# A change to a kernel

A Trainium2 kernel in raw Bass. Each change is traced through the code before it is run; then its result is given, and at the end why.

## The inputs

From the reference program:

~~~python
D_MODEL = 2048
BATCH = 1
SEQ = 256
DEPTH = 2
POOL_WIDTH = D_MODEL // 2
POOL_WINDOWS = (2, 4, 8, 16)
POOL_GROUP = POOL_WIDTH // len(POOL_WINDOWS)
HEAD_DIM = 128
N_HEADS = (D_MODEL - POOL_WIDTH) // HEAD_DIM
N_KV = 2
GROUP_SIZE = N_HEADS // N_KV
ATT_WIDTH = N_HEADS * HEAD_DIM
KV_WIDTH = N_KV * HEAD_DIM
CMP_LEN = 32
CMP_STRIDE = 16
SLC_LEN = 64
SLC_TOPK = 16
WIN = 512
Q_BLOCK = 128
SLC_Q_CHUNK = 32
D_FF = -(-8 * D_MODEL // (3 * 256)) * 256
IN_COLS = POOL_WIDTH + ATT_WIDTH + 6 * KV_WIDTH + 3 * N_HEADS
NORM_EPS = 1e-6
NEG_INF = -1e30
FORCE_BONUS = 1e3
kernel_name = "hymba_pool_nsa_alibi_adaln_block"
_drawn_inputs = setup_inputs
def setup_inputs(seed: int = 0) -> dict:
    key = jax.random.key(seed)
    ks = jax.random.split(key, 17)
    f32 = jnp.float32
    nrm = lambda k, shape, s: jax.random.normal(k, shape, f32) * s
    L = DEPTH
    return {
        "x": nrm(ks[0], (BATCH, SEQ, D_MODEL), 1.0),
        "c": nrm(ks[1], (BATCH, D_MODEL), 1.0),
        "w_ada": nrm(ks[2], (L, D_MODEL, 6 * D_MODEL), 0.5 * D_MODEL ** -0.5),
        "b_ada": nrm(ks[3], (L, 6 * D_MODEL), 0.02),
        "norm_g": 1.0 + nrm(ks[4], (L, 2, D_MODEL), 0.05),
        "w_in": nrm(ks[5], (L, D_MODEL, IN_COLS), D_MODEL ** -0.5),
        "q_gain": 1.0 + nrm(ks[6], (L, HEAD_DIM), 0.05),
        "k_gain": 1.0 + nrm(ks[7], (L, 3, HEAD_DIM), 0.05),
        "pe_cmp": nrm(ks[8], (L, 2, CMP_LEN, HEAD_DIM), 0.5),
        "w_cmp1": nrm(ks[9], (L, 2, CMP_LEN * HEAD_DIM, HEAD_DIM), (CMP_LEN * HEAD_DIM) ** -0.5),
        "w_cmp2": nrm(ks[10], (L, 2, HEAD_DIM, HEAD_DIM), HEAD_DIM ** -0.5),
        "w_pool": nrm(ks[11], (L, len(POOL_WINDOWS), POOL_GROUP, POOL_GROUP), POOL_GROUP ** -0.5),
        "pool_scale": 1.0 + nrm(ks[12], (L, POOL_WIDTH), 0.05),
        "w_out": nrm(ks[13], (L, D_MODEL, D_MODEL), D_MODEL ** -0.5),
        "w_gate_up": nrm(ks[14], (L, D_MODEL, 2 * D_FF), D_MODEL ** -0.5),
        "w_down": nrm(ks[15], (L, D_FF, D_MODEL), D_FF ** -0.5),
    }
def setup_inputs(seed=0):
    import zlib
    import numpy as np
    out = dict(_drawn_inputs(seed))
    spreads = {}
    factors = {'q_gain': 8.0, 'k_gain': 8.0, 'pool_scale': 4.175}
    for name, (base, spread) in spreads.items():
        noise = np.random.default_rng([zlib.crc32(name.encode()), seed]).standard_normal(out[name].shape)
        drawn = base * np.exp(spread * noise) if base else spread * noise
        out[name] = __import__('jax').numpy.asarray(drawn.astype(out[name].dtype))
    for name, factor in factors.items():
        out[name] = (out[name] * factor).astype(out[name].dtype)
    return out
~~~

## The kernel

This version passes the check below. Parts that the changes do not touch are left out, as marked.

~~~python
from collections import namedtuple
from contextlib import ExitStack
import numpy as np
import concourse.bass as bass
from concourse import mybir
ALU = mybir.AluOpType
ACT = mybir.ActivationFunctionType
F32 = mybir.dt.float32
F32R = mybir.dt.float32r
I32 = mybir.dt.int32
X = mybir.AxisListType.X
P = 128
D, T, DEPTH = 2048, 256, 2
TOKS = T // P
KT = D // P
POOL, HEADS, KV, DH = 1024, 8, 2, 128
REP = HEADS // KV
POOL_WINDOWS = (2, 4, 8, 16)
PG = POOL // len(POOL_WINDOWS)
CMP_LEN, CMP_STRIDE = 32, 16
# ... lines 21 to 30 left out
T_U0, T_POOL, T_PASS2, T_MLP = 26, (32, 37), 44, 52
# ... lines 32 to 41 left out
TILES = T_MLP + PARTS * PART_TILES + LAST_TILES
# ... lines 43 to 57 left out
NSTEP = 16
# ... lines 59 to 77 left out
S_USE = ordered(
    [(0, 0, "kv"), (13, 0, "logits"), (15, MID, "gates turned"), (28, MID, "q 1")]
    + [(STEP_PERIODS[n], SIDE, f"scores {n}") for n in range(NSTEP)]
    + [(STEP_PERIODS[4 * u + 4], MID, f"cmp probs {u}") for u in range(4)]
    + [(POOLED_AT[i], MID, f"pooled {i}") for i in range(4)])
M_USE = ordered(
    [(0, 0, "kv"), (14, 0, "hidden"), (24, SIDE, "hidden turned"), (25, MID, "cmp out"),
     (27, MID, "cmp scores 0"), (29, MID, "cmp scores 1")]
    + [(GATE_AT[n], MID, f"gate {n}") for n in range(2)])
A_USE = ordered(
# ... lines 88 to 90 left out
    + [(STEP_PERIODS[n + 1], SIDE, f"probs {n}") for n in range(NSTEP)]
    + [(MIX_AT[i], MID, f"mix {i}") for i in range(4)]
    + [(50 + j, 0, f"norm2 {j}") for j in range(0, 8, 2)])
B_USE = ordered(
    [(-9 + j, 0, f"norm1 {j}") for j in range(1, 8, 2)]
    + [(11, SIDE, "kv 0"), (14, SIDE, "kv 1"), (16, SIDE, "kv 2"), (24, SIDE, "q 0")]
    + [(STEP_PERIODS[4 * u + 2], SIDE, f"heads {u}") for u in range(4)]
    + [(50 + j, 0, f"norm2 {j}") for j in range(1, 8, 2)])
A_MLP, B_MLP = len(A_USE), len(B_USE)
# ... lines 100 to 104 left out
ADA_K = D // 2
# ... lines 106 to 115 left out
def ada_order():
    return [AdaHalf(g.layer, g.vec, g.first + f, a, i, a * g.n + f)
            for i, g in enumerate(ADA_GROUPS) for a in range(2) for f in range(g.n)]
ADA_GROUPS = ada_groups()
ADA = ada_order()
GROUP = 8
# ... lines 122 to 130 stand in the diff
    mlp = T_MLP + PART_TILES
    stages = [(0, ROOM[0], 12), (0, {t: 2 for t in range(T_MLP + 7, mlp)}, 4),
              (0, {t: 1 + ((t - mlp) % 3 == 2 or t - mlp in (3, 6)) for t in range(mlp, TILES - 1)}, 16),
              (1, ROOM[1], 4),
              (1, {T_MLP + j: 2 - (j >= 7 and j % 2) for j in range(3, PART_TILES)}, 4)]
    sums, q = {}, FIRST_HALVES
    for layer, room, groups in stages:
        end = q + groups * GROUP
        for t in sorted(room):
            n = min(room[t], end - q)
            if n:
                sums[layer, t] = range(q, q + n)
            q += n
        assert q == end, "no room"
# ... lines 145 to 168 stand in the diff
        if q == FIRST_HALVES - 1:
            last = {s: (0, b) for s, (_, b) in last.items()}
    return out
# ... lines 172 to 177 stand in the diff
SCALE_GROUPS = [g for g in ADA_GROUPS if g.vec in (SC1, SC2)]
GATE_GROUPS = [g for g in ADA_GROUPS if g.vec in (G1, G2)]
CV = {"pool_scale": 0, "q_gain": 8, "k_gain": 9, "pe": 12}
CV_N = 76
NV_GAIN = 6 * KT * DEPTH
# ... lines 183 to 187 left out
def constants():
# ... lines 189 to 195 left out
    cmp = k[:, K_CMP:K_SEEN].reshape(P, KV, TOKS, REP, NC)
    for g in range(KV):
        for q in range(TOKS):
            for r in range(REP):
# ... lines 200 to 206 left out
def pool_matrices():
    out = np.zeros((P, len(POOL_WINDOWS), 3 * P), np.float32)
    t = np.arange(T)
    for i, w in enumerate(POOL_WINDOWS):
        count = np.minimum(t + 1, w)
# ... lines 212 to 218 left out
        self.layer = self.part = None
# ... lines 220 to 226 left out
    def __init__(self, sem, per_layer, per_part=0, start=0):
        self.sem, self.per_layer, self.per_part, self.start = sem, per_layer, per_part, start
    def at(self, here, n):
        return here.value(n + self.start, self.per_layer, self.per_part)
class Bank:
    def __init__(self, tile, full, free):
        self.tile, self.full, self.free = tile, full, free
def build(nc, x_in, x_turned, stream, w_ada, vec, vec_all, c_row, const, gate_row, out):
    ctx = ExitStack()
    with ctx:
        def sb(name, shape, dt=F32):
            return ctx.enter_context(nc.sbuf_tensor(name, shape, dt))
        def count(name, per_layer=0, per_part=0, start=0):
            return Count(ctx.enter_context(nc.semaphore(name)), per_layer, per_part, start)
# ... lines 241 to 246 left out
        ada = [sb(f"ada{s}", [P, ADA_K]) for s in range(ADA_RING)]
# ... lines 248 to 254 left out
        bufb = sb("bufb", [P, 2, 512])
        uc = sb("uc", [P, 1024])
        kT = sb("kT", [P, 2, KV, T])
        val = sb("val", [P, TOKS, 2, KV * DH])
# ... lines 259 to 261 left out
        pcT = sb("pcT", [NC, REP * P])
        kcT = sb("kcT", [P, KV, 16])
        vcmp = sb("vcmp", [NC, KV, DH])
        hid = sb("hid", [P, 2, BLK])
        pc = sb("pc", [P, KV, TOKS * REP, NC])
# ... lines 267 to 269 left out
        ss, ss_win = sb("ss", [P, TOKS, 4]), sb("ss_win", [P, TOKS, 4])
        root, root_err = sb("root", [P, 8]), sb("root_err", [P, 8])
        m8, f8 = sb("m8", [P, 8]), sb("f8", [P, 8])
        nmax, sums, fac = sb("nmax", [P, 2, 2]), sb("sums", [P, 2, 2]), sb("fac", [P, 2, 2])
        ada_buf = [a[:] for a in ada]
        ada_buf += [qT[:, tok].rearrange("p h t -> p (h t)") for tok in range(TOKS)]
# ... lines 276 to 281 stand in the diff
        ps = [ctx.enter_context(nc.psum_tensor(f"ps{b}", [P, 512], F32)) for b in range(8)]
        a_uses, b_uses = A_MLP + PARTS * 3 + 2, B_MLP + PARTS * 3 + 2
        bank_s = Bank(ps[4], count("s_full", len(S_USE)), count("s_free", len(S_USE), 0, 1))
        bank_m = Bank(ps[7], count("m_full", len(M_USE)), count("m_free", len(M_USE), 0, 1))
        bank_a = Bank(ps[5], count("a_full", a_uses, 3), count("a_free", a_uses, 3, 1))
        bank_b = Bank(ps[6], count("b_full", b_uses, 3), count("b_free", b_uses, 3, 1))
        raw_landed = [count(f"raw_landed{s}", 4 * TILES, 4 * PART_TILES) for s in range(4)]
        raw_free = [count(f"raw_free{s}", TILES // 4, PART_TILES // 4) for s in range(4)]
# ... lines 290 to 296 stand in the diff
        lo_ready = count("lo_ready", HALVES, PART_HALVES)
        gemm_done = count("gemm_done", 2 * HALVES, 2 * PART_HALVES, 8)
        chunk_free = [count(f"chunk_free{b}", CHUNKS // 2, PART_CHUNKS // 2, 1) for b in range(4)]
        stage_ready = count("stage_ready", STAGES)
        rs_ready, norm_staged = count("rs_ready"), count("norm_staged", 16)
# ... lines 302 to 311 left out
        ada_summed = count("ada_summed")
# ... lines 313 to 316 left out
        exped, fac_ready, p_ready = count("exped", NSTEP), count("fac_ready", NSTEP), count("p_ready", NSTEP)
# ... lines 318 to 325 left out
        gate_part = (bufb[0:KT, 0, 0:P], pooledT[0:KT, 0, 0:P])
        def gate_last(layer, n):
            return max(q for q, h in enumerate(ADA) if (h.layer, h.vec) == (layer, (G1, G2)[n]))
# ... lines 329 to 335 left out
        def step_of(n):
            u = n // REP
# ... lines 338 to 341 left out
        def _(sp):
            sp.dma_start(nv[:], vec_all).then_inc(nv_landed.sem, 16)
            sp.dma_start(x[:].rearrange("p q d -> p (q d)"), x_turned).then_inc(turned_landed.sem, 16)
            sp.dma_start(k_sb[:], const).then_inc(first_landed.sem, 16)
            flat = stream.rearrange("l t p c -> (l t) p c")
            def load(n):
                s, cols = n % 4, tile_cols(n % TILES)
                if n in RAW_AFTER:
                    sp.wait_ge(ada_summed.sem, RAW_AFTER[n])
# ... lines 351 to 356 left out
                sp.dma_start(raw[s][:, 0:cols], flat[n, :, 0:cols]).then_inc(raw_landed[s].sem, 16)
            def spread_gate(layer, n):
# ... lines 359 to 361 left out
                if i == 0:
                    sp.wait_ge(ada_summed.sem, GATE_FREE)
# ... lines 364 to 369 left out
            for layer in range(DEPTH):
                for t in range(TILES):
                    if t not in DIRECT and layer * TILES + t + 4 < DEPTH * TILES:
                        load(layer * TILES + t + 4)
                    for d in FREED_LATE.get(t, ()):
# ... lines 375 to 387 left out
        def _(pool):
            for q, (s, _, before) in enumerate(ADA_SLOT[:FIRST_HALVES]):
                if before is not None:
                    pool.wait_ge(ada_summed.sem, before + 1)
                pool.dma_start(ada_buf[s], w_ada[q]).then_inc(ada_first[s].sem, 16)
            def load_ada(q):
                s, _, before = ADA_SLOT[q]
                if before is not None:
                    pool.wait_ge(ada_summed.sem, before + 1)
                pool.dma_start(ada_buf[s], w_ada[q]).then_inc(ada_landed[s].sem, 16)
            here = Place()
            for q in range(FIRST_HALVES, FIRST_HALVES + len(FIRST_RING)):
                load_ada(q)
            for layer in range(DEPTH):
                here.layer = layer
                for t in range(TILES):
# ... lines 404 to 422 stand in the diff
            def chunk(c):
                out = []
                for tok in range(TOKS):
                    b = chunk_bank(c, tok)
                    out.append((ps[b], chunk_free[b].sem, chunk_free[b].at(here, c // 2)))
                return out
            def window_chunk():
                return [(bank.tile, bank.free.sem, bank.free.at(here, uses["kv"]))
                        for bank, uses in ((bank_s, S_USE), (bank_m, M_USE))]
            def block_of(t, banks, rows, first, last, a, tok, within=None):
# ... lines 433 to 436 left out
                for k in range(2):
                    if k == 1 and within is not None:
# ... lines 439 to 442 left out
                    end = last and a == 1 and k == 1
# ... lines 444 to 452 left out
            def tile(t, banks, rows, first, last, between=None):
                for a in range(2):
                    split_ready(t, a)
                    for tok in range(TOKS):
                        block_of(t, banks, rows, first, last, a, tok)
                    if a == 0 and between is not None:
# ... lines 459 to 589 left out
            def stage_turn(bank, use, st, tok, n, stage=None):
                stage = bufb[:, tok] if stage is None else stage
                pe.wait_ge(bank.free.sem, bank.free.at(here, use))
                if st is not None:
                    pe.wait_ge(stage_ready.sem, stage_ready.at(here, st + 1))
# ... lines 595 to 610 left out
            def gate_logits():
                loaded(T_GL)
                pe.wait_ge(bank_s.free.sem, bank_s.free.at(here, S_USE["logits"]))
# ... lines 614 to 619 left out
                mm.then_inc(bank_s.full.sem, 1)
            def gates_turn():
                pe.wait_ge(bank_s.free.sem, bank_s.free.at(here, S_USE["gates turned"]))
# ... lines 623 to 625 left out
                mm.then_inc(bank_s.full.sem, 1)
# ... lines 627 to 659 left out
            def kcmp_turn():
                pe.wait_ge(bank_a.free.sem, bank_a.free.at(here, A_USE["kcmp"]))
                pe.wait_ge(stage_ready.sem, stage_ready.at(here, ST_KCMP + 1))
# ... lines 663 to 665 left out
            def cmp_scores(g):
                pe.wait_ge(bank_m.free.sem, bank_m.free.at(here, M_USE[f"cmp scores {g}"]))
                pe.wait_ge(bank_a.free.sem, bank_a.free.at(here, A_USE["kcmp"] + 1))
                pe.wait_ge(bank_a.free.sem, bank_a.free.at(here, A_USE[f"q {g}"] + 1))
                if g == 0:
                    pe.wait_ge(bank_b.free.sem, bank_b.free.at(here, B_USE["q 0"] + 1))
                else:
                    pe.wait_ge(bank_s.free.sem, bank_s.free.at(here, S_USE["q 1"] + 1))
# ... lines 674 to 679 left out
            def scores(n):
                u, g, q, h, nk = step_of(n)
                pe.wait_ge(bank_s.free.sem, bank_s.free.at(here, S_USE[f"scores {n}"]))
                if n == 0:
                    pe.wait_ge(bank_a.free.sem, bank_a.free.at(here, A_USE["q 0"] + 1))
                    pe.wait_ge(bank_b.free.sem, bank_b.free.at(here, B_USE["q 0"] + 1))
                pe.matmul(bank_s.tile[:, 0:2 * nk], qT[:, q, h, :], kT[:, :, g, 0:nk], start=True,
                          stop=True).then_inc(bank_s.full.sem, 1)
# ... lines 688 to 695 left out
            def cmp_probs_turn(u):
                g, q = u // TOKS, u % TOKS
                pe.wait_ge(bank_s.free.sem, bank_s.free.at(here, S_USE[f"cmp probs {u}"]))
# ... lines 699 to 701 left out
                mm.then_inc(bank_s.full.sem, 1)
            def head_out(n):
                u, g, q, h, nk = step_of(n)
                r = n % REP
                if r == 0:
                    pe.wait_ge(bank_b.free.sem, bank_b.free.at(here, B_USE[f"heads {u}"]))
# ... lines 708 to 715 left out
                if r == REP - 1:
                    pe.wait_ge(bank_s.free.sem, bank_s.free.at(here, S_USE[f"cmp probs {u}"] + 1))
                    pe.matmul(bank_b.tile[:], vcmp[:, g, :], pcT[:], start=False, stop=True)\
                        .then_inc(bank_b.full.sem, 1)
# ... lines 720 to 729 left out
            def pooled(i):
                pe.wait_ge(bank_s.free.sem, bank_s.free.at(here, S_USE[f"pooled {i}"]))
# ... lines 732 to 744 left out
                mm.then_inc(bank_s.full.sem, 1)
            def mix(i):
                pe.wait_ge(bank_a.free.sem, bank_a.free.at(here, A_USE[f"mix {i}"]))
                pe.wait_ge(bank_s.free.sem, bank_s.free.at(here, S_USE[f"pooled {i}"] + 1))
# ... lines 749 to 754 left out
            def gate_turn(t):
# ... lines 756 to 758 left out
                pe.wait_ge(ada_summed.sem, gate_last(here.layer, n) + 1)
# ... lines 760 to 783 left out
            def mlp_part(o, ups, groups, last=False):
# ... lines 785 to 789 left out
                def turn(k):
# ... lines 791 to 822 left out
            pe.sem_inc(bank_b.full.sem, 4)
            pe.sem_inc(bank_b.free.sem, 4)
# ... lines 825 to 833 left out
            for layer in range(DEPTH):
# ... lines 835 to 869 left out
                for n, tiles in enumerate(T_PASS1):
                    for i, t in enumerate(tiles):
# ... lines 872 to 875 left out
                        if n == 0 and i == 1:
                            for u in (0, 1):
                                pe.wait_ge(bank_b.free.sem, bank_b.free.at(here, B_USE[f"heads {u}"] + 1))
                        tile(t, chunk(C_PASS1 + n), a_rows(2 * i), i == 0, i == 1, lambda t=t: middle(t))
                for n in range(3):
                    for i in range(2):
# ... lines 882 to 886 left out
                        if n == 0 and i == 1:
                            for u in (2, 3):
                                pe.wait_ge(bank_b.free.sem, bank_b.free.at(here, B_USE[f"heads {u}"] + 1))
# ... lines 890 to 899 left out
        def _(act):
            here = Place()
            def split_hi(t, a):
# ... lines 903 to 905 left out
                if here.layer or h >= UNSPLIT + 4:
                    act.wait_ge(gemm_done.sem, gemm_done.at(here, freed(here.layer, h) if here.part is None else 2 * h - 6))
                act.activation(whi[h % 4][:].rearrange("p k c -> p (k c)"),
                               raw[t % 4][:, a * 1024:(a + 1) * 1024], ACT.Copy).then_inc(hi_ready.sem, 1)
# ... lines 910 to 930 left out
            def copy_window():
                for tok, bank in enumerate((bank_s, bank_m)):
# ... lines 933 to 938 left out
                    act.activation(val[:, tok, 1, :], bank.tile[:, 256:512], ACT.Copy).then_inc(bank.free.sem, 1)
            def take(bank, use, dst, src, scale=1.0):
                act.wait_ge(bank.full.sem, bank.full.at(here, use + 1))
                act.activation(dst, src, ACT.Copy, scale=scale).then_inc(bank.free.sem, 1)
            def norm(which, t0):
# ... lines 944 to 957 left out
                def modulate(j, i, src, cols):
                    k = 2 * j + i
                    return act.activation(bufa[:, j % 2, i * T + cols.start:i * T + cols.stop],
                                          src[:, i * T + cols.start:i * T + cols.stop],
                                          ACT.Identity, bias=mod[:, 2 * which - 2, k:k + 1],
                                          scale=mod[:, 2 * which - 1, k:k + 1])
# ... lines 964 to 973 left out
                for j in range(2):
                    act.wait_ge(early_turned.sem, 2 * meet + j + 1)
                    modulate(j, 0, bank_uses[j][0].tile, slice(0, P))
                    modulate(j, 1, bank_uses[j][0].tile, slice(0, P)).then_inc(early_scaled.sem, 1)
                    act.wait_ge(early_scaled.sem, 2 * meet + j + 1)
                    high(j, slice(0, P)).then_inc(early_hi.sem, 1)
# ... lines 980 to 985 left out
                for j in range(8):
                    bank, uses = bank_uses[j % 2]
                    use = uses[f"norm{which} {j}"]
                    cols = slice(P, T) if j < 2 else slice(0, T)
# ... lines 990 to 997 left out
                    modulate(j, 1, bank.tile, cols).then_inc(bank.free.sem, 1)
                    act.wait_ge(bank.free.sem, bank.free.at(here, use + 1))
                    high(j, cols).then_inc(norm_hi.sem, 1)
# ... lines 1001 to 1007 left out
            def first_norm():
                act.wait_ge(turned_landed.sem, 16)
# ... lines 1010 to 1014 left out
                for p in range(8):
                    act.wait_ge(first_staged.sem, p // 2 + 1)
                    act.wait_ge(scale_ready.sem, p + 1)
                    for k in (2 * p, 2 * p + 1):
                        act.activation(xT[:, k, :], xT[:, k, :], ACT.Identity, bias=mod[:, 0, k:k + 1],
                                       scale=mod[:, 1, k:k + 1]).then_inc(first_h.sem, 1)
# ... lines 1021 to 1038 left out
            def exp(n):
                u, g, q, h, nk = step_of(n)
                act.wait_ge(bank_s.free.sem, bank_s.free.at(here, S_USE[f"scores {n}"] + 1))
                for b in range(2):
                    row = bufa[:, n % 2, b * nk:(b + 1) * nk]
                    last = act.activation(row, row, ACT.Exp, scale=-1.0, bias=nmax[:, n % 2, b:b + 1],
                                          accum_out=sums[:, n % 2, b:b + 1])
                last.then_inc(exped.sem, 1)
            def weigh(n):
                nk = step_of(n)[4]
                act.wait_ge(fac_ready.sem, fac_ready.at(here, n + 1))
                for b in range(2):
                    row = bufa[:, n % 2, b * nk:(b + 1) * nk]
                    last = act.activation(row, row, ACT.Copy, scale=fac[:, n % 2, b:b + 1])
                last.then_inc(p_ready.sem, 1)
            def cmp_exp(g):
                act.wait_ge(cmp_biased.sem, cmp_biased.at(here, g + 1))
                row = pc[:, g].rearrange("p n c -> p (n c)")
                act.activation(row, row, ACT.Exp).then_inc(cmp_exped.sem, 1)
            def heads_to_rows(u):
                g, q = u // TOKS, u % TOKS
                act.wait_ge(bank_b.full.sem, bank_b.full.at(here, B_USE[f"heads {u}"] + 1))
# ... lines 1061 to 1063 left out
            def mixed(i):
# ... lines 1065 to 1067 left out
                for d in range(2):
                    k = 2 * i + d
                    last = act.activation(a_hi[:, k, :], bank_a.tile[:, d * T:(d + 1) * T], ACT.Copy,
                                          scale=cv[:, CV["pool_scale"] + k:CV["pool_scale"] + k + 1])
                last.then_inc(mix_hi.sem, 1)
            def period(t, nxt):
# ... lines 1074 to 1084 left out
                if t == 15:
                    act.wait_ge(bank_s.full.sem, bank_s.full.at(here, S_USE["logits"] + 1))
                    act.sem_inc(raw_free[T_GL % 4].sem, 1)
                    act.wait_ge(blocks_ready.sem, blocks_ready.at(here, 2))
                    act.activation(uc[:, 2 * P:4 * P], bank_s.tile[:, 0:T], ACT.Copy).then_inc(bank_s.free.sem, 1)
                    act.wait_ge(cv_landed.sem, cv_landed.at(here, 16))
                    take_keys(0)
                if t == 17:
                    act.wait_ge(bank_s.full.sem, bank_s.full.at(here, S_USE["gates turned"] + 1))
                    act.activation(gates[:].rearrange("p q h b -> p q (h b)"),
                                   bank_s.tile[:, 0:TOKS * BLK].rearrange("p (q n) -> p q n", q=TOKS)[:, :, 0:24],
                                   ACT.Exp, scale=-1.0).then_inc(bank_s.free.sem, 1)
                    take_keys(1)
                if t == 20:
                    copy_chunk(T_Q0[3], C_Q, lambda tok: bufb[:, tok, :],
# ... lines 1100 to 1106 left out
                if t == 24:
                    act.wait_ge(bank_m.full.sem, bank_m.full.at(here, M_USE["hidden turned"] + 1))
                    act.activation(hid[:].rearrange("p i n -> p (i n)"), bank_m.tile[:, 0:2 * BLK], ACT.Exp, scale=-1.0)\
                        .then_inc(hid_exp.sem, 1)
                    take_queries(0, ((bank_a, A_USE), (bank_b, B_USE)))
# ... lines 1112 to 1115 left out
                if t == 26:
                    copy_chunk(25, C_Q + 1, lambda tok: bufb[:, tok, :], lambda tok: uc[:, tok * 512:(tok + 1) * 512])
                    if here.layer == 0:
                        act.sem_inc(raw_free[T_Q1[3] % 4].sem, 1)
                if 1 <= m <= NSTEP:
# ... lines 1121 to 1130 left out
                if nxt is not None:
                    split_hi(nxt, 0)
                if 0 <= m < NSTEP:
                    exp(m)
                if nxt is not None:
                    split_hi(nxt, 1)
                if 0 <= m < NSTEP:
                    weigh(m)
# ... lines 1139 to 1144 stand in the diff
                if t == 29:
                    cmp_exp(1)
                for u in range(4):
                    if t == STEP_PERIODS[4 * u + 4]:
                        take(bank_s, S_USE[f"cmp probs {u}"], pcT[:], bank_s.tile[0:NC, :])
# ... lines 1150 to 1152 left out
                for i in range(4):
                    if t == POOLED_AT[i]:
                        take(bank_s, S_USE[f"pooled {i}"], pooledT[:].rearrange("p k t -> p (k t)"),
                             bank_s.tile[:])
                take_gate(t)
                if t in (46, 48, 50):
# ... lines 1159 to 1164 stand in the diff
                for g in range(KV):
                    act.activation(pooledT[0:NC, 0, g * DH:(g + 1) * DH], bank_m.tile[0:NC, g * DH:(g + 1) * DH],
                                   ACT.Square, accum_out=ss_win[0:NC, 0, g:g + 1])
                act.activation(pooledT[0:NC, 1, :], bank_m.tile[0:NC, 0:256], ACT.Copy)
                act.activation(vcmp[:].rearrange("p g d -> p (g d)"), bank_m.tile[0:NC, 256:512], ACT.Copy)\
                    .then_inc(bank_m.free.sem, 1)
            def take_keys(branch):
                for tok, (bank, uses) in enumerate(((bank_a, A_USE), (bank_b, B_USE))):
# ... lines 1173 to 1175 left out
            def take_queries(g, banks):
                for tok, (bank, uses) in enumerate(banks):
                    take(bank, uses[f"q {g}"], qT[:, tok, REP * g:REP * (g + 1), :],
                         bank.tile[:].rearrange("p (r t) -> p r t", r=REP), qgs[:, 0:1])
            def mlp_part(o, ups, groups, last):
                t0, c0 = T_MLP + o * PART_TILES, C_MLP + o * PART_CHUNKS
# ... lines 1182 to 1193 left out
                def rows(k):
                    bank, base = (bank_a, A_MLP) if k % 2 == 0 else (bank_b, B_MLP)
                    act.wait_ge(bank.full.sem, bank.full.at(here, base + 3 * o + k // 2 + 1))
                    act.activation(a_hi[:, 2 * k:2 * k + 2, :].rearrange("p k t -> p (k t)"), bank.tile[:],
                                   ACT.Copy).then_inc(ff_hi.sem, 1)
                for m in range(7 if o == 0 else 0, tiles - 1 if last else tiles):
# ... lines 1200 to 1202 left out
                    if last and m == tiles - 2:
# ... lines 1204 to 1237 left out
        def _(dve):
# ... lines 1239 to 1250 left out
            def ada_sums(halves):
                for q in halves:
                    layer, vec, f, a, group, place = ADA[q]
                    g = ADA_GROUPS[group]
                    s, n, _ = ADA_SLOT[q]
                    dve.wait_ge((ada_first if q < FIRST_HALVES else ada_landed)[s].sem, 16 * (n + 1))
                    if vec in (G1, G2):
                        n_gate = 2 * layer + (vec == G2)
                        if n_gate and f == 0 and a == 1:
                            before = divmod(n_gate - 1, 2)
                            dve.wait_ge(bank_m.full.sem, before[0] * len(M_USE) + M_USE[f"gate {before[1]}"] + 1)
# ... lines 1262 to 1270 left out
                    if q >= g.n:
                        dve.wait_ge(ada_summed.sem, q - g.n + 1)
                    dve.tensor_tensor_reduce(ada_buf[s], ada_buf[s], cond[:, a * ADA_K:(a + 1) * ADA_K], 1.0, start,
                                             ALU.mult, ALU.add, total).then_inc(ada_summed.sem, 1)
# ... lines 1275 to 1277 left out
                    if vec in (SC1, SC2):
                        b = NV_GAIN + (layer * 2 + (vec == SC2)) * KT + first
                        cols = mod[:, which, first:f + 1]
                        dve.wait_ge(ada_summed.sem, q + 1)
                        dve.scalar_tensor_tensor(cols, cols, 1.0, nv[:, b:b + g.n], ALU.add, ALU.mult)\
                            .then_inc(scale_ready.sem, 1)
            def rstd(v, width, done=None):
# ... lines 1285 to 1289 left out
                dve.tensor_scalar(v, v, 1.0 / width, EPS, ALU.mult, ALU.add).then_inc(dve_step.sem, 1)
                dve.wait_ge(dve_step.sem, step())
                inverse_root(v, y, e, done)
            def inverse_root(v, y, e, done):
# ... lines 1294 to 1303 left out
                last = dve.scalar_tensor_tensor(v, e, 5.0, y, ALU.add, ALU.mult)
                if done is not None:
                    last.then_inc(done.sem, 1)
# ... lines 1307 to 1320 left out
            def norm(which, t0):
# ... lines 1322 to 1329 left out
                def root_of(tok):
                    dve.wait_ge(squared.sem, squared.at(old, squares + tok + 1))
                    dve.scalar_tensor_tensor(rs[:, tok:tok + 1], ssq[:, tok, 3:4], 1.0 / D, part_mean[:, tok:tok + 1],
                                             ALU.mult, ALU.add).then_inc(dve_step.sem, 1)
# ... lines 1334 to 1339 left out
                def early_low(j):
                    dve.wait_ge(early_hi.sem, 2 * meet + j + 1)
                    low(j, slice(0, P)).then_inc(early_h.sem, 1)
# ... lines 1343 to 1347 left out
                dve.tensor_scalar(part_mean, part_mean, 1.0 / D, EPS, ALU.mult, ALU.add).then_inc(dve_step.sem, 1)
# ... lines 1349 to 1359 left out
                for j in range(8):
# ... lines 1361 to 1363 left out
                    low(j, slice(P, T) if j < 2 else slice(0, T)).then_inc(h_ready.sem, 1)
# ... lines 1365 to 1373 left out
            def first_norm():
# ... lines 1375 to 1378 left out
                def low(p):
                    dve.wait_ge(norm_hi.sem, p + 1)
                    pair = slice(2 * p, 2 * p + 2)
# ... lines 1382 to 1388 left out
                dve.tensor_scalar(root_row, bank_a.tile[:, 0:T], 1.0 / D, EPS, ALU.mult, ALU.add)\
# ... lines 1390 to 1403 left out
            def scale_heads(by, tok, rows, n):
                heads = rows.rearrange("p (n d) -> p n d", n=n)
                part = rows.shape[0]
                dve.tensor_tensor(heads, heads, by[0:part, tok, 0:n].unsqueeze(2).to_broadcast([part, n, DH]),
                                  ALU.mult).then_inc(stage_ready.sem, 1)
            def stage_rstd(c, n):
# ... lines 1410 to 1412 left out
                rstd(ss[:, :, 0:n], DH)
            def window_keys():
                dve.wait_ge(bank_s.free.sem, bank_s.free.at(here, S_USE["kv"] + 1))
                dve.wait_ge(bank_m.free.sem, bank_m.free.at(here, M_USE["kv"] + 1))
                rstd(ss_win[:, :, 0:KV], DH)
                for tok in range(TOKS):
# ... lines 1419 to 1424 stand in the diff
                for tok in range(TOKS):
                    scale_heads(ss, tok, bufb[:, tok, 0:n * DH], n)
            def blocks(i):
                if i == 0:
                    dve.wait_ge(bank_a.free.sem, bank_a.free.at(here, A_USE["kv 0"] + 1))
                    dve.wait_ge(bank_b.free.sem, bank_b.free.at(here, B_USE["kv 0"] + 1))
# ... lines 1431 to 1434 left out
                for a in range(2):
                    o = CV["pe"] + i * CMP_LEN + a * CMP_STRIDE
                    pe_cols = cv[:, o:o + CMP_STRIDE].unsqueeze(1).to_broadcast([P, NC, CMP_STRIDE])
                    for g in range(KV):
                        last = dve.tensor_tensor(dst[:, g, :, a * CMP_STRIDE:(a + 1) * CMP_STRIDE],
                                                 src[:, g, a:a + NC, :], pe_cols, ALU.add)
                last.then_inc(blocks_ready.sem, 1)
            def sigmoid_gates():
                dve.wait_ge(bank_s.free.sem, bank_s.free.at(here, S_USE["gates turned"] + 1))
# ... lines 1444 to 1448 left out
            def silu_hidden():
# ... lines 1450 to 1455 left out
                dve.tensor_tensor(rows, bank_m.tile[:, 0:2 * BLK], rows, ALU.mult).then_inc(bank_m.free.sem, 1)
            def take_cmp():
                rows = pooledT[0:NC, 1, :]
                dve.wait_ge(bank_m.free.sem, bank_m.free.at(here, M_USE["cmp out"] + 1))
                rstd(ss_win[0:NC, 0, 0:KV], DH)
                scale_heads(ss_win, 0, rows, KV)
            def cmp_bias(g):
                use = M_USE[f"cmp scores {g}"]
                n = TOKS * REP * NC
                row = pc[:, g].rearrange("p n c -> p (n c)")
# ... lines 1466 to 1471 left out
                dve.tensor_tensor(scored, scored, slopes.unsqueeze(1).unsqueeze(3).to_broadcast([P, TOKS, REP, NC]),
                                  ALU.mult).then_inc(dve_step.sem, 1)
# ... lines 1474 to 1493 left out
            def bias(n):
                u, g, q, h, nk = step_of(n)
                use = S_USE[f"scores {n}"]
                if n >= 2:
                    dve.wait_ge(bank_a.full.sem, bank_a.full.at(here, A_USE[f"probs {n - 2}"] + 1))
                dve.wait_ge(bank_s.full.sem, bank_s.full.at(here, use + 1))
                dist = k_sb[:, K_DIST + 2 * P - nk:K_DIST + 2 * P]
                for b in range(2):
                    last = dve.tensor_tensor_reduce(bufa[:, n % 2, b * nk:(b + 1) * nk],
                                                    bank_s.tile[:, b * nk:(b + 1) * nk], dist, -2.0 ** -(h + 1), 3e38,
                                                    ALU.add, ALU.min, nmax[:, n % 2, b:b + 1])
                last.then_inc(bank_s.free.sem, 1)
            def scale(n):
# ... lines 1507 to 1512 left out
                dve.tensor_tensor(fac[:, n % 2], fac[:, n % 2], gates[:, q, h, 1:3], ALU.mult)\
                    .then_inc(fac_ready.sem, 1)
            def heads_to_rows(u):
# ... lines 1516 to 1519 left out
                dve.tensor_tensor(lo[:, r0:r0 + 4, q * P:(q + 1) * P],
                                  bank_b.tile[:].rearrange("p (r t) -> p r t", r=REP),
                                  hi[:, r0:r0 + 4, q * P:(q + 1) * P].bitcast(F32), ALU.subtract)\
                    .then_inc(bank_b.free.sem, 1)
            def mixed(i):
                dve.wait_ge(mix_hi.sem, mix_hi.at(here, i + 1))
                for d in range(2):
                    k = 2 * i + d
                    last = dve.scalar_tensor_tensor(
                        a_lo[:, k, :], bank_a.tile[:, d * T:(d + 1) * T],
                        cv[:, CV["pool_scale"] + k:CV["pool_scale"] + k + 1],
                        a_hi[:, k, :].bitcast(F32), ALU.mult, ALU.subtract)
                last.then_inc(bank_a.free.sem, 1)
            def into_x(m, t, c, n, buf):
                if m in (0, 8):
                    dve.wait_ge(gate_landed.sem, 16 * (2 * here.layer + (m == 8) + 1))
# ... lines 1536 to 1543 stand in the diff
                        .then_inc(chunk_free[b].sem, 1)
                for tok in range(TOKS):
                    b = chunk_bank(c, tok)
                    dve.wait_ge(chunk_free[b].sem, chunk_free[b].at(here, c // 2 + 1))
                    xs = x[:, tok, n * 512:(n + 1) * 512]
                    dve.tensor_tensor(xs, xs, buf[:, tok, :], ALU.add).then_inc(x_updated.sem, 1)
            def conditioning(t):
                ada_sums(ADA_SUMS.get((here.layer, t), ()))
            def period(t, nxt):
                m = STEP_PERIODS.index(t) if t in STEP_PERIODS else -1
                if 0 <= m < NSTEP:
# ... lines 1555 to 1558 left out
                if nxt is not None:
# ... lines 1560 to 1564 left out
                if 0 <= m < NSTEP:
                    scale(m)
                if nxt is not None:
                    split_lo(nxt, 1)
                if t == 11:
                    dve.wait_ge(cv_landed.sem, cv_landed.at(here, 16))
                    dve.tensor_scalar(qgs[:], cv[:, CV["q_gain"]:CV["q_gain"] + 1], DH ** -0.5, None, ALU.mult)
                    stage_rstd(C_KV + 1, 2)
                    stage_scale(2)
# ... lines 1574 to 1579 left out
                if t == 20:
                    stage_rstd(C_Q, 4)
                    steepen(0)
                    stage_scale(4)
                if t == 24:
# ... lines 1585 to 1592 stand in the diff
                    cmp_bias(1)
                for i in range(4):
                    if t == MIX_AT[i]:
                        mixed(i)
                for n in range(4):
                    if t == (38, 40, 42, 44)[n]:
                        into_x(n, T_PASS1[n][1], C_PASS1 + n, n, bufb)
                if t in (46, 48, 50):
                    n = (t - 46) // 2
                    into_x(4 + n, T_PASS2 + 2 * n + 1, C_PASS2 + n, n, bufb)
# ... lines 1603 to 1606 left out
            def mlp_part(o, ups, groups, last):
                t0, c0 = T_MLP + o * PART_TILES, C_MLP + o * PART_CHUNKS
                tiles = 4 * (ups + groups)
                def times_up(k):
                    if k >= 2:
                        bank, base = (bank_a, A_MLP) if k % 2 == 0 else (bank_b, B_MLP)
                        dve.wait_ge(bank.full.sem, bank.full.at(here, base + 3 * o + (k - 2) // 2 + 1))
                    for tok in range(TOKS):
                        dve.wait_ge(silu_done.sem, silu_done.at(here, 12 * o + 2 * k + tok + 1))
                        b = chunk_bank(c0 + k, tok)
                        dve.tensor_tensor(bufb[:, k % 2, tok * 256:(tok + 1) * 256],
                                          bufa[:, k % 2, tok * 256:(tok + 1) * 256], ps[b][:, 256:512],
                                          ALU.mult).then_inc(chunk_free[b].sem, 1)
                def rows(k):
                    bank = bank_a if k % 2 == 0 else bank_b
# ... lines 1622 to 1627 left out
                for m in range(7 if o == 0 else 0, tiles - 1 if last else tiles):
# ... lines 1629 to 1631 left out
                    if last and m == tiles - 2:
# ... lines 1633 to 1705 left out
        for cols in pairs:
# ... lines 1707 to 1742 left out
~~~

## The check

Each version is built for the chip and then run in the instruction-level simulator with its race detector on. The run must end, and the outputs must be finite and agree with the reference within bounds. A version can fail by a data race, a semaphore race, a deadlock, NaN or inf, wrong values, a read of memory that it has not written, or a refusal by the build. The simulator fills memory that was never written with NaN and refuses most reads of bytes that still belong to an earlier tile.

## Change 1, to the kernel above

~~~diff
--- before.py
+++ after.py
@@ -122,9 +122,9 @@
 FIRST_HALVES = 8 * GROUP
 assert len(ADA) == 2 * 6 * KT * DEPTH
 ATT_SPLIT = [t for t in range(10, T_MLP) if t not in DIRECT]
-ROOM = ({10: 3, 11: 2, 12: 5, 15: 5, 17: 4, 18: 5, 20: 2, 22: 4, 24: 2, 25: 2, 26: 2, 27: 1, 28: 2, 29: 5, 30: 2,
-         31: 3, 33: 5, 34: 4, 35: 2, 36: 3, 38: 2, 39: 4, 40: 1, 41: 3, 42: 2, 43: 4, 45: 3, 47: 3, 49: 2} |
-        {T_MLP + j: n for j, n in ((1, 2), (2, 1), (3, 2), (4, 2), (5, 2))},
+ROOM = ({10: 3, 11: 2, 12: 5, 15: 5, 17: 4, 18: 4, 20: 2, 22: 4, 24: 2, 25: 2, 26: 2, 27: 1, 28: 3, 29: 4, 30: 3,
+         31: 4, 33: 4, 34: 4, 35: 3, 36: 4, 38: 1, 39: 5, 40: 1, 41: 3, 42: 1, 43: 4, 45: 2, 47: 2, 49: 2} |
+        {T_MLP + j: n for j, n in ((1, 2), (2, 2), (3, 2), (4, 2), (5, 2))},
         {4: 1, 5: 2, 6: 1, 7: 2, 8: 1, 9: 2, 10: 2, 11: 1, 12: 2, 15: 2, 17: 1, 18: 1, 20: 1, 22: 2, 24: 1, 26: 1, 27: 2,
          28: 2, 29: 2, 30: 2, 31: 1})
 def ada_schedule():
@@ -145,24 +145,28 @@
     assert q == len(ADA)
     return sums
 ADA_SUMS = ada_schedule()
-RING, FIRST_RING, LATE_RING = (0, 1, 2), (0, 1, 2, 9, 10), (3, 4, 5, 7, 0, 1, 2, 6, 8)
-FIRST_TO, LATE_FROM = 33, 45
+RING, LATE_RING, LATE_FROM = (0, 1, 2), (3, 4, 5, 7, 0, 1, 2, 6, 8), 45
+FIRST_RING = (0, 1, 2, 9, 10)
+EARLY_RINGS = ((25, FIRST_RING), (33, FIRST_RING + (11, 12, 13, 14)), (37, (0, 1, 2, 12, 14)), (44, (0, 1, 2, 7)))
 def ada_ring(layer, t):
-    if layer == 0 and t <= FIRST_TO:
-        return FIRST_RING
-    return LATE_RING if layer == 0 and t >= LATE_FROM else RING
+    if layer == 0 and t < LATE_FROM:
+        return next(ring for to, ring in EARLY_RINGS if t <= to)
+    return LATE_RING if layer == 0 else RING
 def ada_slots():
     last, out = {}, []
-    turn, of = 0, None
+    used, of = {}, ()
     rings = {q: ada_ring(layer, t) for (layer, t), qs in ADA_SUMS.items() for q in qs}
     for q in range(len(ADA)):
         if q < FIRST_HALVES:
             s = q % ADA_SLOTS
         else:
             if rings[q] is not of:
-                turn, of = 0, rings[q]
-            s = of[turn % len(of)]
-            turn += 1
+                for i, s in enumerate(rings[q]):
+                    if s not in of or rings[q] is LATE_RING:
+                        used[s] = q + i / 16 - (2 * len(ADA) if rings[q] is LATE_RING else 0)
+                of = rings[q]
+            s = min(of, key=lambda s: used.get(s, -1))
+            used[s] = q
         n, before = last.get(s, (0, None))
         out.append((s, n, before))
         last[s] = (n + 1, q)
@@ -172,6 +176,10 @@
 ADA_SLOT = ada_slots()
 ADA_NEXT = {before: q for q, (_, _, before) in enumerate(ADA_SLOT)}
 GATE_FREE = max(q for q, (s, _, _) in enumerate(ADA_SLOT) if s in (9, 10)) + 1
+X_SLOTS = ((11, 13), (12, 14))
+X_FREE = [max(q for q, (s, _, _) in enumerate(ADA_SLOT) if s in slots) + 1 for slots in X_SLOTS]
+NEW_AT = {t: [q for q, (s, n, before) in enumerate(ADA_SLOT) if q >= FIRST_HALVES and before is None and s in slots]
+          for t, slots in ((26, (11, 12, 13, 14)), (38, (7,)), (43, (3, 4, 5)), (45, (6, 8)))}
 ADA_LATE = min(q for (layer, t), qs in ADA_SUMS.items() if layer == 0 and t >= LATE_FROM for q in qs)
 FREED_LATE = {12: (13, 14), 15: (16,), 18: (19,), 20: (21,), 24: (23,), 33: (32,), 38: (37,)}
 assert sorted(t for ts in FREED_LATE.values() for t in ts) == sorted(DIRECT)
@@ -276,6 +284,7 @@
         ada_buf += [kT[:].rearrange("p b g t -> p (b g t)"), val[:].rearrange("p q b d -> p (q b d)"), uc[:],
                     pT[:].rearrange("p a b -> p (a b)"), gate[:, 0:ADA_K], gate[:, ADA_K:D]]
         assert len(ada_buf) == ADA_SLOTS
+        ada_buf += [x[:, tok, h * ADA_K:(h + 1) * ADA_K] for tok in range(TOKS) for h in range(2)]
         xT = x[:].rearrange("p q d -> p (q d)").rearrange("p (k t) -> p k t", k=KT)
         ident = k_sb[:, K_ID:K_ID + P]
         ones = k_sb[:, K_ONE:K_ONE + P]
@@ -290,7 +299,8 @@
         ada_first = [count(f"ada_first{s}") for s in range(ADA_SLOTS)]
         ada_landed = {s: count(f"ada_landed{s}") for s in sorted({s for s, _, _ in ADA_SLOT[FIRST_HALVES:]})}
         first_landed = count("first_landed")
-        x_landed, turned_landed = count("x_landed"), count("turned_landed")
+        x_landed, turned_landed = [count(f"x_landed{h}") for h in range(2)], count("turned_landed")
+        root_ready = count("root_ready", 1)
         squares_summed, first_staged, first_h = count("squares_summed"), count("first_staged"), count("first_h")
         cv_landed, nv_landed = count("cv_landed", 16), count("nv_landed")
         hi_ready = count("hi_ready", HALVES, PART_HALVES)
@@ -404,19 +414,25 @@
                     if layer == 0 and t == T_U0:
                         pool.wait_ge(gemm_done.sem, gemm_done.start + 2 * UNSPLIT)
                         pool.wait_ge(h_ready.sem, 8)
-                        for tok in range(TOKS):
-                            pool.dma_start(x[:, tok, :], x_in[tok * P:(tok + 1) * P, :]).then_inc(x_landed.sem, 16)
+                    if layer == 0 and t == 38:
+                        pool.wait_ge(bank_s.full.sem, bank_s.full.at(here, S_USE["pooled 3"] + 1))
+                    if layer == 0 and t == 43:
+                        pool.wait_ge(bank_s.full.sem, bank_s.full.at(here, S_USE[f"scores {NSTEP - 1}"] + 1))
+                    if layer == 0 and t == 45:
+                        pool.wait_ge(bank_b.full.sem, bank_b.full.at(here, B_USE["heads 3"] + 1))
+                    if layer == 0:
+                        for q in NEW_AT.get(t, ()):
+                            load_ada(q)
+                    for h, at in enumerate((34, 38)):
+                        if layer == 0 and t == at:
+                            pool.wait_ge(ada_summed.sem, X_FREE[h])
+                            for tok in range(TOKS):
+                                cols = slice(h * ADA_K, (h + 1) * ADA_K)
+                                pool.dma_start(x[:, tok, cols], x_in[tok * P:(tok + 1) * P, cols])\
+                                    .then_inc(x_landed[h].sem, 16)
                     for q in ADA_SUMS.get((layer, t), ()):
                         if ADA_NEXT.get(q) is not None:
                             load_ada(ADA_NEXT[q])
-                    if layer == 0 and t == 43:
-                        pool.wait_ge(bank_s.full.sem, bank_s.full.at(here, S_USE[f"scores {NSTEP - 1}"] + 1))
-                        for i in range(4):
-                            load_ada(ADA_LATE + i)
-                    if layer == 0 and t == 45:
-                        pool.wait_ge(bank_b.full.sem, bank_b.full.at(here, B_USE["heads 3"] + 1))
-                        for i in (7, 8):
-                            load_ada(ADA_LATE + i)
         @block.tensor
         def _(pe):
             here = Place()
@@ -1139,6 +1155,7 @@
                 if t == 25:
                     take_cmp()
                 if t == 27:
+                    scale_queries()
                     cmp_exp(0)
                 if t == 28:
                     take_queries(1, ((bank_a, A_USE), (bank_s, S_USE)))
@@ -1159,6 +1176,13 @@
                     n = (t - 46) // 2
                     for tok in range(TOKS):
                         square(2 * n + tok, n, tok, 8 + 2 * n + tok + 1)
+            def scale_queries():
+                act.wait_ge(root_ready.sem, root_ready.at(here, 1))
+                for tok in range(TOKS):
+                    for i in range(REP):
+                        row = bufb[:, tok, i * DH:(i + 1) * DH]
+                        last = act.activation(row, row, ACT.Copy, scale=ss[:, tok, i:i + 1])
+                    last.then_inc(stage_ready.sem, 1)
             def take_cmp():
                 act.wait_ge(bank_m.full.sem, bank_m.full.at(here, M_USE["cmp out"] + 1))
                 act.sem_inc(raw_free[T_CMP2 % 4].sem, 1)
@@ -1419,6 +1443,9 @@
                     scale_heads(ss_win, tok, qT[:, tok, 4:6].rearrange("p h t -> p (h t)"), KV)
             def steepen(g):
                 by = k_sb[:, K_UP + REP * g:K_UP + REP * (g + 1)].unsqueeze(1).to_broadcast([P, TOKS, REP])
+                if g == 1:
+                    dve.tensor_tensor(ss[:], ss[:], by, ALU.mult).then_inc(root_ready.sem, 1)
+                    return
                 dve.tensor_tensor(ss[:], ss[:], by, ALU.mult).then_inc(dve_step.sem, 1)
                 dve.wait_ge(dve_step.sem, step())
             def stage_scale(n):
@@ -1536,8 +1563,8 @@
                 for tok in range(TOKS):
                     b = chunk_bank(c, tok)
                     dve.wait_ge(gemm_done.sem, gemm_done.at(here, 2 * half_of(t) + 2 + tok + 1))
-                    if m == 0 and tok == 0 and here.layer == 0:
-                        dve.wait_ge(x_landed.sem, 32)
+                    if m in (0, 2) and tok == 0 and here.layer == 0:
+                        dve.wait_ge(x_landed[m // 2].sem, 32)
                     if m > 0:
                         dve.wait_ge(x_updated.sem, x_updated.at(here, 2 * m - 1 + tok))
                     dve.tensor_tensor(buf[:, tok, :], ps[b][:], gate[:, n * 512:(n + 1) * 512], ALU.mult)\
@@ -1585,8 +1612,6 @@
                     silu_hidden()
                 if t == 25:
                     take_cmp()
-                if t == 27:
-                    stage_scale(4)
                 if t == 27:
                     cmp_bias(0)
                 if t == 29:
~~~

### Trace

**Step 1. The diff, in order.**
- `ROOM`: how many ada halves are summed per period in layer 0.
- `FIRST_TO` goes; `EARLY_RINGS` gives the slot set per period, with new slots 11 to 14.
- `ada_slots`: the turn counter becomes a least-recently-used choice through `used`.
- `X_SLOTS`, `X_FREE`, `NEW_AT` are new.
- `ada_buf` gains four views of `x`, appended after the `ADA_SLOTS` assert.
- `x_landed` becomes two semaphores; `root_ready` is new.
- Pool queue: `x` is loaded in halves at 34 and 38, and late slots come from `NEW_AT` instead of `ADA_LATE + i`.
- Scaling of queries 1 in `bufb` moves from the vector engine to the scalar engine.
- `into_x` waits on one x half at `m` 0 and one at `m` 2.

**Step 2. Does the new `ROOM` still fill its stage?** It needs 12 × 8 = 96. The running sum over 10..49 is 3, 5, 10, 15, 19, 23, 25, 29, 31, 33, 35, 36, 39, 43, 46, 50, 54, 58, 61, 65, 66, 71, 72, 75, 76, 80, 82, 84, 86. The MLP entries add 10, giving 96, so `assert q == end` holds. Period 10 sums halves 64, 65, 66; period 11 sums 67, 68; period 12 sums 69 to 73.

**Step 3. Slot numbers.** `ada_buf` has 3 ada tiles, 2 of `qT`, then `kT`, `val`, `uc`, `pT` and two gate halves: 11 entries, so `ADA_SLOTS` is 11. The new views are 11 = x[tok 0, half 0], 12 = (0, 1), 13 = (1, 0), 14 = (1, 1). `X_SLOTS = ((11, 13), (12, 14))` therefore matches column halves 0 and 1.

**Step 4. `ada_slots` at its first ring, by hand.** The state is `used, of = {}, ()`. At q = 64, `rings[q]` is `FIRST_RING` and `of` is empty, so every slot receives `q + i / 16`: slot 0 = 64.0, slot 1 = 64.0625, slot 2 = 64.125, slot 9 = 64.1875, slot 10 = 64.25. `min` picks slot 0, then `used[0] = 64`.
- q = 65: slot 0 holds 64 and slot 1 holds 64.0625, so slot 0 is picked again; `used[0] = 65`.
- q = 66 takes slot 1, 67 slot 2, 68 slot 9, 69 slot 10, 70 slot 0.

The old turn counter gave 64..68 the slots 0, 1, 2, 9, 10. Now `ADA_SLOT[65]` is (0, 1, 64), and 69 is the first half in slot 10.

**Step 5. What does Pool do with that table?** The unchanged prologue is `for q in range(FIRST_HALVES, FIRST_HALVES + len(FIRST_RING)): load_ada(q)`, that is 64..68.
- `load_ada(64)` loads slot 0.
- `load_ada(65)` waits `ada_summed >= 65`, which the vector engine reaches by summing 64 in period 10; it then loads slot 0.
- 66, 67 and 68 follow; their predecessors are first halves, already summed.

Then the period loop reaches t = 10. `ADA_SUMS[0, 10]` is 64..66, and `ADA_NEXT[64]` is 65, so `load_ada(65)` runs a second time. Its only wait is again `ada_summed >= 65`, already met.

**Step 6. Is the second load of half 65 ordered with anything?** Both DMAs write all of `ada0`, and nothing waits between them on the first one's completion. One queue does not help: the Trainium skill's DMA page says two DMAs through the same engine and queue are not ordered in their writes, and nothing orders the 16 engines. The vector engine's sum of 65 waits `ada_landed[0] >= 32` (n = 1), then reads and writes slot 0 in place by `tensor_tensor_reduce(ada_buf[s], ada_buf[s], ...)`. The duplicate DMA does not wait for `ada_summed >= 66`, so it writes beneath that instruction. The same semaphore receives 16 from each DMA, so the wait for 32 can also be filled by a mixture. This is a data race, with a semaphore race beside it.

**Step 7. Who loads half 69?** The prologue stops at 68. Slot 10's last first half is 54 (10, 21, 32, 43, 54), so `ADA_NEXT[54]` is 69. `ADA_SUMS` starts at `q = FIRST_HALVES`, hence 54 never occurs there. `NEW_AT` does not list slot 10. Nobody loads 69, and the vector engine's wait for `ada_landed[10] >= 16` in period 12 can never end. That is a hang, later than the duplicate load of period 10.

**Step 8. Are slots 3 to 8 loaded later?** `NEW_AT` requires `before is None`. At q = 63 the table becomes `last = {s: (0, b) ...}`, with `b` the last first half: for slot 7 that is 62, not None. Only 11 to 14 pass the filter, so the lists for 38, 43 and 45 are empty, while the removed `ADA_LATE + i` loads have no successor. This is a second certain hang, if execution came that far.

**Step 9. The x slots.** Slots 11 and 13 are in the ring until 33; `X_FREE[0]` is waited at 34 before DMA into half 0. Slots 12 and 14 end by 37 and are waited at 38. `NEW_AT[26]` comes after the waits for `gemm_done` and for `h_ready >= 8` at `T_U0` = 26, which together guard the old xT contents. `into_x` for columns 0..1023 (m 0, 1) waits half 0, and m = 2 waits half 1. Each count is 32 for two DMAs, a full total. These close.

**Step 10. Query scaling.** `scale_queries` multiplies `bufb` by a [P, 1] scale read from `ss`, in SBUF: legal on the scalar engine. `steepen(1)` increments `root_ready` on the multiply that produces `ss`, and the scalar engine waits for it. `stage_ready` still gains two, one per token. The surrounding calls at 26 and 27 on the vector side are partly left out, so no more is claimed.

**Step 11. Weighing.** Three faults stand. The repeated load of half 65 is met first, in period 10, and its writes are unordered on every schedule. The missing load of 69 would hang in period 12, and the missing loads of slots 3 to 8 later. The forecast is that the race detector reports the overlapping accesses to `ada0`; the hang is the chief alternative if it stays silent there.

Verdict before the run: it fails with a data race (chance of passing: 4 in 100).

### Result

The version failed with a data race.

~~~text
RaceCondition: Single-core race (core 0)
WRITE(ada0) without proper synchronization with prior op WRITE(ada0) that updates ada_landed0 to 32, but this WRITE only waited on ada_landed0 >= 16. Both are SDMA packets (numbered per (queue, engine) ring, over the whole run, in the order their producers registered them): prior is packets on SWDGE queue 0 (qPoolDynamic) engines 0,1,2,3,4,5,6,7,8,9,10,11,12,13,14,15 (#65 on engine 0); current is packets on SWDGE queue 0 (qPoolDynamic) engines 0,1,2,3,4,5,6,7,8,9,10,11,12,13,14,15 (#69 on engine 0): same ring (engine 0), but no packet from #65 up to (not including) #69 carries DMB or WB, and a [cut]
Prior Instruction I-944 :  PL DMACopy wait:S[ada_summed]>=65 out=[dt.float32@ada0_set:[[1024, 128], [1, 1024]]] in=[dt.float32@w_ada_set+8519680:[[1024, 128], [1, 1024]]] queue=qPoolDynamic mode=Copy oob_is_err=True cce_op=AluOpType.bypass single_packet=False ant_dge_precooked=False  update:S[ada_landed0]+=16
Current Instruction I-952 :  PL DMACopy wait:S[ada_summed]>=65 out=[dt.float32@ada0_set:[[1024, 128], [1, 1024]]] in=[dt.float32@w_ada_set+8519680:[[1024, 128], [1, 1024]]] queue=qPoolDynamic mode=Copy oob_is_err=True cce_op=AluOpType.bypass single_packet=False ant_dge_precooked=False  update:S[ada_landed0]+=16
~~~

## Trying a fix

Steps 4, 5 and 6 found it: prior I-944 and current I-952 both load half 65 into `ada0` behind `ada_summed` >= 65. Unstamped first slots restore 0, 1, 2, 9, 10, curing step 7 too; step 8's `before is None` slip is mended with `n == 0`.

~~~diff
--- before.py
+++ after.py
@@ -163,5 +163,5 @@
             if rings[q] is not of:
                 for i, s in enumerate(rings[q]):
-                    if s not in of or rings[q] is LATE_RING:
+                    if of and s not in of or rings[q] is LATE_RING:
                         used[s] = q + i / 16 - (2 * len(ADA) if rings[q] is LATE_RING else 0)
                 of = rings[q]
@@ -179,5 +179,5 @@
 X_SLOTS = ((11, 13), (12, 14))
 X_FREE = [max(q for q, (s, _, _) in enumerate(ADA_SLOT) if s in slots) + 1 for slots in X_SLOTS]
-NEW_AT = {t: [q for q, (s, n, before) in enumerate(ADA_SLOT) if q >= FIRST_HALVES and before is None and s in slots]
+NEW_AT = {t: [q for q, (s, n, before) in enumerate(ADA_SLOT) if q >= FIRST_HALVES and n == 0 and s in slots]
           for t, slots in ((26, (11, 12, 13, 14)), (38, (7,)), (43, (3, 4, 5)), (45, (6, 8)))}
 ADA_LATE = min(q for (layer, t), qs in ADA_SUMS.items() if layer == 0 and t >= LATE_FROM for q in qs)
~~~

Halves 64 to 68 now take slots 0, 1, 2, 9, 10 through the default -1, so the prologue loads each once. `NEW_AT` then gives 103 to 106, 133, 144 to 146 and 151, 152; every other half follows its predecessor. The remaining risk is a hidden fault: whether "pooled 3" is the last reader of `uc` and comes early enough for Pool at 38, and the partly printed waits around `scale_queries`. The recount makes passing likelier than not. Chance of passing: 77 in 100.

The patched version passed the check.

The pass confirms that the two patched lines together suffice under the check; neither ran alone, and the patched version was not run on a chip. It cures the fault: each half from 64 on is issued once, the new rings and the split loads of `x` stay, and no wait is added. The two risks named in the forecast rest on left-out lines, and the pass rules them out only as far as the check reaches.

## Why change 1 failed

The Trainium skill's DMA page gives the deciding rule: DMAs on one engine and queue do not order their writes, and here nothing waits between the two on the first one's completion. Before the change the turn counter gave each prologue load its own slot. A chip would be harmed too (not run): the duplicate's increments can help fill the wait for 32 before all of half 65 has landed, and half 69 is never loaded.

The trace in hindsight. The forecast was right: step 4's slot table and step 5's second `load_ada(65)` decided it. Steps 3, 5, 7 and 8 take three ada tiles although the value of `ADA_RING` is left out. Step 10 leaves unprinted vector calls open.

The hangs of steps 7 and 8 were not reached in the failing run. The patched version has neither: slot 10 goes to half 68, inside the prologue, and `n == 0` in `NEW_AT` admits the first late loads of slots 3 to 8, whose `before` values are 58 to 63. The results do not test steps 9 and 10 separately.

To carry over. When a fixed rotation becomes a least-recently-used choice, run the first picks by hand against the starting values, and compare them with any prologue that assumes one distinct slot per load, so that each load is issued exactly once.
